# A change to a kernel

A Trainium2 kernel in raw Bass. Each change is traced through the code before it is run; then its result is given, and at the end why.

## The inputs

From the reference program:

~~~python
D_MODEL = 1024
BATCH = 1
SEQ = 512
DEPTH = 1
CHUNK = 64
Q_BLOCK = 128
EPS = 1e-6
GLA_HEADS = 4
GLA_DK = D_MODEL // 2 // GLA_HEADS
GLA_DV = D_MODEL // GLA_HEADS
GLA_GATE_RANK = 16
GLA_GATE_TEMP = 16.0
DSA_HEADS = 8
DSA_HEAD_DIM = 128
IDX_HEADS = 8
IDX_DIM = 64
TOPK_MAX = 256
N_GROUPS = 4
EXPERTS_PER_GROUP = 8
N_EXPERTS = N_GROUPS * EXPERTS_PER_GROUP
TOP_K_EXPERTS = 2
EXPERT_HIDDEN = D_MODEL // 2
GLA_QK_W = GLA_HEADS * GLA_DK
GLA_V_W = GLA_HEADS * GLA_DV
DSA_W = DSA_HEADS * DSA_HEAD_DIM
IN_SPLITS = (GLA_QK_W, GLA_QK_W, GLA_V_W, GLA_GATE_RANK, GLA_V_W,
             DSA_W, DSA_W, DSA_W, IDX_HEADS * IDX_DIM, IDX_DIM, IDX_HEADS,
             D_MODEL, D_MODEL)
IN_WIDTH = sum(IN_SPLITS)
kernel_name = "hybrid_gla_dsa_hiermoe_block"
_drawn_inputs = setup_inputs
def setup_inputs(seed: int = 0) -> dict:
    key = jax.random.key(seed)
    ks = jax.random.split(key, 24)
    f32 = jnp.float32
    L, D, F = DEPTH, D_MODEL, EXPERT_HIDDEN
    def nrm(k, shape, scale):
        return jax.random.normal(k, shape, f32) * scale
    return {
        "x": nrm(ks[0], (BATCH, SEQ, D), 1.0),
        "norm1_g": 1.0 + nrm(ks[1], (L, D), 0.05),
        "w_in": nrm(ks[2], (L, D, IN_WIDTH), D ** -0.5),
        "gla_w_a2": nrm(ks[3], (L, GLA_GATE_RANK, GLA_QK_W), GLA_GATE_RANK ** -0.5),
        "gla_b_a": nrm(ks[4], (L, GLA_QK_W), 0.02),
        "gla_norm_g": 1.0 + nrm(ks[5], (L, GLA_DV), 0.05),
        "dsa_q_norm_g": 1.0 + nrm(ks[6], (L, DSA_HEAD_DIM), 0.05),
        "dsa_k_norm_g": 1.0 + nrm(ks[7], (L, DSA_HEAD_DIM), 0.05),
        "idx_k_ln_g": 1.0 + nrm(ks[8], (L, IDX_DIM), 0.05),
        "idx_k_ln_b": nrm(ks[9], (L, IDX_DIM), 0.02),
        "w_branch_gla": nrm(ks[10], (L, GLA_V_W, D), GLA_V_W ** -0.5),
        "w_branch_dsa": nrm(ks[11], (L, DSA_W, D), DSA_W ** -0.5),
        "w_out": nrm(ks[12], (L, D, D), D ** -0.5),
        "norm2_g": 1.0 + nrm(ks[13], (L, D), 0.05),
        "w_router_group": nrm(ks[14], (L, D, N_GROUPS), D ** -0.5),
        "b_router_group": nrm(ks[15], (L, N_GROUPS), 0.01),
        "w_router_expert": nrm(ks[16], (L, D, N_EXPERTS), D ** -0.5),
        "b_router_expert": nrm(ks[17], (L, N_EXPERTS), 0.01),
        "w_exp_gate": nrm(ks[18], (L, N_EXPERTS, D, F), D ** -0.5),
        "w_exp_up": nrm(ks[19], (L, N_EXPERTS, D, F), D ** -0.5),
        "w_exp_down": nrm(ks[20], (L, N_EXPERTS, F, D), F ** -0.5),
    }
def setup_inputs(seed=0):
    import zlib
    import numpy as np
    out = dict(_drawn_inputs(seed))
    spreads = {}
    factors = {'gla_b_a': 5.175,
     'dsa_q_norm_g': 3.841,
     'dsa_k_norm_g': 3.947,
     'idx_k_ln_b': 3.817,
     'b_router_group': 31.508,
     'b_router_expert': 5.509}
    for name, (base, spread) in spreads.items():
        noise = np.random.default_rng([zlib.crc32(name.encode()), seed]).standard_normal(out[name].shape)
        drawn = base * np.exp(spread * noise) if base else spread * noise
        out[name] = __import__('jax').numpy.asarray(drawn.astype(out[name].dtype))
    for name, factor in factors.items():
        out[name] = (out[name] * factor).astype(out[name].dtype)
    return out
~~~

## The kernel

This version passes the check below. Parts that the changes do not touch are left out, as marked.

~~~python
from contextlib import ExitStack
import numpy as np
import concourse.bass as bass
from concourse import mybir
ALU = mybir.AluOpType
ACT = mybir.ActivationFunctionType
F32 = mybir.dt.float32
F32R = mybir.dt.float32r
BF16 = mybir.dt.bfloat16
I32 = mybir.dt.int32
U32 = mybir.dt.uint32
AX = mybir.AxisListType.X
P = 128
CHUNK = 64
# ... lines 15 to 17 left out
TOP_E = 2
SLOTS = 48
WIDE = 64
NEG = -1.0e30
TAKEN = -3.0e38
PIECE = 4096
# ... lines 24 to 26 left out
    def did(self, instruction):
        instruction.then_inc(self.sem, 1)
        self.n += 1
        return self.n
    def settle(self, n=None):
        self.eng.wait_ge(self.sem, self.base + (self.n if n is None else n))
def encoder_block(nc, x, norm1_g, w_in, gla_w_a2, gla_b_a, gla_norm_g, dsa_q_norm_g, dsa_k_norm_g,
# ... lines 34 to 36 left out
    _, S, D = x.shape
# ... lines 38 to 43 left out
    ID = idx_k_ln_g.shape[1]
    G = w_router_group.shape[2]
    NE = w_router_expert.shape[2]
# ... lines 47 to 50 left out
    T = S // P
    K = D // P
# ... lines 53 to 63 left out
    PAIRS_E = NE // 2
# ... lines 65 to 71 left out
    x2_rows = nc.dram_tensor("x2_rows", (S, D), F32).ap()
# ... lines 73 to 77 left out
    with ExitStack() as ctx:
        def sem(name):
            return ctx.enter_context(nc.semaphore(name))
        def sb(name, shape, dt=F32):
            return ctx.enter_context(nc.sbuf_tensor(name, shape, dt))
# ... lines 83 to 100 left out
        bank = [ctx.enter_context(nc.psum_tensor(f"bank{i}", [P, 512], F32)) for i in range(8)]
        def piece(i, n=1, words=None, off=0):
            return arena[:, i * PIECE + off:i * PIECE + off + (words or n * PIECE - off)]
        def piece_r(i, words=PIECE, off=0):
# ... lines 105 to 107 left out
        PAIR = PIECE // 2
# ... lines 109 to 125 left out
        x2T = piece(9).rearrange("p (k t) -> p k t", k=K)
# ... lines 127 to 129 left out
        def m2(off, words):
            return work[:, off:off + words]
# ... lines 132 to 146 left out
        gnorm = m2(3840, DV)
        prob = [m2(512 * i, 512) for i in range(4)]
        probT = [m2(2048 + 512 * i, 512) for i in range(2)]
        mtmp = [m2(512 * i, 512) for i in range(2)]
        squares = m2(0, 512)
# ... lines 152 to 157 stand in the diff
        cnt, more, xinc, mbase = [piece(9, words=NE, off=(MORE + T + i) * NE) for i in range(4)]
        assert (MORE + T + 4) * NE <= 1024
        ring = (1, 2, 3, 0, 5, 7, 4)
        R = len(ring)
        w_place = [piece(i).rearrange("p (k f) -> p k f", k=K) for i in ring]
# ... lines 163 to 166 left out
        def both_of(e):
            i, j = ring[2 * e % R], ring[(2 * e + 1) % R]
            a, b = min(i, j), max(i, j)
            both = arena[:, a * PIECE:(b + 1) * PIECE].rearrange("p (q w) -> p q w", w=PIECE)[:, ::(b - a), :]
            return both.rearrange("p q (k f) -> p q k f", k=K), int(i > j)
        def product_bank(e):
            return bank[{1: 6, NE - 1: 4}.get(e, 0)]
# ... lines 174 to 180 left out
        hTe = [m2(512 * i, 512).rearrange("p (k s) -> p k s", k=K) for i in range(2)]
# ... lines 182 to 188 left out
        ident = sb("ident", [P, P])
        before = sb("before", [P, P], BF16)
        ones_b = sb("ones_b", [P, P], BF16)
        chunk_of = sb("chunk_of", [P, 2])
        one = sb("one", [P, 1])
        eps = sb("eps", [P, 1])
# ... lines 195 to 201 stand in the diff
        tok_iota = sb("tok_iota", [P, S])[:, :]
        g1c = sb("g1c", [P, K])
# ... lines 204 to 218 left out
        g2c = sb("g2c", [P, K])
# ... lines 220 to 223 left out
        m_ms = sb("m_ms", [P, 1])
        slot_no = sb("slot_no", [P, WIDE])
# ... lines 226 to 231 stand in the diff
        lg = sb("lg", [P, T, 8])
        tg = sb("tg", [P, T, G])
# ... lines 234 to 239 left out
        rk = sb("rk", [P, TOP_E, T])
# ... lines 241 to 246 left out
        idx_pair = sb("idx_pair", [P, PAIRS_E], I32)
# ... lines 248 to 269 left out
        wgu_loaded = [sem(f"wgu_loaded{i}") for i in range(R)]
# ... lines 271 to 274 left out
        N_IQ, N_GQ, N_GK, N_GV, N_GR, N_Q, N_DV, N_SA, N_END = [
# ... lines 276 to 287 left out
        def quarter(kind, q):
            at = pair_places(q // 2)[kind == w_hi]
            i, off = at // 2, at % 2 * PAIR
# ... lines 291 to 318 left out
        COMB_BANKS = (2, 3, 6)
        COPIED = {3: 0, TILES - 1: 4}
# ... lines 321 to 327 stand in the diff
            return 16 * (e // 3 + 3)
        def combined_in(e):
# ... lines 330 to 352 left out
        def _(sp):
# ... lines 354 to 370 left out
            with nc.allow_non_contiguous_dma(reason="a few narrow columns, once"):
# ... lines 372 to 375 left out
                sp.dma_start(router_b[:, 0:G], b_router_group[0].partition_broadcast(P)).then_inc(small, 16)
                sp.dma_start(router_b[:, G:G + NE], b_router_expert[0].partition_broadcast(P)).then_inc(small, 16)
                sp.dma_start(g2c[:, :], norm2_g[0].rearrange("(k p) -> p k", p=P)).then_inc(small, 16)
                sp.dma_start(g2w[:, :], norm2_g[0].rearrange("(p k) -> p k", k=K)).then_inc(small, 16)
                sp.dma_start(wr[:, :, 0:G], w_router_group[0].rearrange("(k p) n -> p k n", p=P)).then_inc(small, 16)
# ... lines 381 to 422 left out
            CHUNKS = slice(0, K), slice(0, K // 2), slice(K // 2, K)
            def load(u, ks=CHUNKS[0]):
                if u // 2 < 2:
                    src = wud_first if u % 2 else wgd_first
                else:
                    src = wud if u % 2 else wgd
                sp.dma_start(w_place[u % R][:, ks, :], src[u // 2][:, ks, :]).then_inc(wgu_loaded[u % R], 16)
            def load_both(e, ks, u):
                sp.dma_start(w_place[2 * e % R][:, ks, :], wgd[e][:, ks, :]).then_inc(wgu_loaded[u % R], 16)
                sp.dma_start(w_place[(2 * e + 1) % R][:, ks, :], wud[e][:, ks, :]).then_inc(wgu_loaded[u % R], 16)
            sp.wait_ge(s["mix_ready"], K)
# ... lines 434 to 445 left out
            load(5, CHUNKS[2])
            sp.wait_ge(s["x_out_ready"], T + 2)
            load_down_half(2, 0)
            sp.wait_ge(s["x_out_ready"], T + 3)
            load_down_half(2, 1, slice(0, 1))
# ... lines 451 to 460 stand in the diff
                load(R, slice(2 * i, 2 * i + 2))
                load(R + 1, slice(2 * i, 2 * i + 2))
            sp.wait_ge(s["gu_ready"], 1)
            load(R, slice(6, K))
            load(R + 1, slice(6, K))
            sp.wait_ge(s["gu_part"], 4)
            load(R + 2, CHUNKS[1])
            load(R + 3, CHUNKS[1])
            sp.wait_ge(s["gu_ready"], 2)
# ... lines 470 to 476 stand in the diff
                    if e < NE - 3:
                        load(2 * e + 2)
                    if e == NE - 2:
                        load_both(e, CHUNKS[1], 2 * e)
                        load_both(e, CHUNKS[2], 2 * e + 1)
# ... lines 482 to 490 left out
            sp.wait_ge(s["gu_ready"], NE - 3)
# ... lines 492 to 514 left out
        def _(pe):
            mm, tr = nc.tensor.matmul, nc.tensor.transpose
# ... lines 517 to 605 left out
            def index_logits(u):
                i, h = u // IH + 1, u % IH
                n, half = (i + 1) * P, slice(h % 2 * ID, h % 2 * ID + ID)
# ... lines 609 to 653 left out
            def pair_kv(t, two):
# ... lines 655 to 661 left out
                for h in (2 * two, 2 * two + 1):
                    for c in range(2):
                        rows = slice(c * CHUNK, (c + 1) * CHUNK)
# ... lines 665 to 668 left out
            def pair_out(t):
# ... lines 670 to 672 left out
                for h in range(GH):
                    for c in range(2):
                        rows = slice(c * CHUNK, (c + 1) * CHUNK)
# ... lines 676 to 778 left out
            def x2_transposes(t, hf):
                pe.wait_ge(s["x2_ready"], T * hf + t + 1)
                if t >= 1:
                    pe.wait_ge(s["x2T_ready"], T * hf + t)
                for k in range(4):
                    last = tr(bank[hf][:, k * P:(k + 1) * P], x2[:, t, (4 * hf + k) * P:(4 * hf + k + 1) * P],
                              ident[:, :])
                last.then_inc(s["x2T_ps"], 1)
            def router_logits(t, hf):
                pe.wait_ge(s["x2T_ready"], T * hf + t + 1)
# ... lines 789 to 798 stand in the diff
                    pe.wait_ge(s["placed"], t)
                for j in range(t + 1):
                    last = mm(bank[2][:, t * NE:(t + 1) * NE], (before if j == t else ones_b)[:, :],
# ... lines 802 to 815 stand in the diff
                hf, t = divmod(n, T)
                m, w = ((mix_hi, wout_hi[hf]), (mix_lo, wout_hi[hf]), (mix_hi, wout_lo[hf]))[i]
                first, last_one = i == PASSES[hf][0], i == PASSES[hf][-1]
                if n >= 4 and first:
                    pe.wait_ge(s["x2_ready"], n - 3)
                if i == LOW_MIX and n == 0:
                    pe.wait_ge(s["mix_lo_ready"], K)
                for k in ks:
                    if t == 0 and first:
                        pe.wait_ge(s["wout_hi_ready"], K * hf + k + 1)
                        if hf == 0:
                            pe.wait_ge(s["mix_hi_ready"], k + 1)
                    if t == 0 and i == LOW_W:
                        pe.wait_ge(wout_lo_ready[hf], k + 1)
                    last = mm(bank[4 + n % 4][:, :], m[:, k, t, :], w[:, k, :],
                              start=(first and k == 0), stop=(last_one and k == K - 1))
                if last_one and K - 1 in ks:
                    last.then_inc(s["x_out_ready"], 1)
                if i == LOW_MIX and t == T - 1:
                    last.then_inc(s["low_mix_used"], 1)
                return last
# ... lines 837 to 846 left out
            FRONT, BACK = range(K // 2), range(K // 2, K)
# ... lines 848 to 853 left out
            out_pass(T, LOW_W, BACK)
            out_pass(T + 1, LOW_W, BACK)
            out_pass(T, HIGH, range(K))
            out_pass(T + 2, LOW_W, BACK)
# ... lines 858 to 870 stand in the diff
                if t < T - 1:
                    pe.wait_ge(s["sel_ready"], t + 1)
# ... lines 873 to 892 stand in the diff
            first_rows(T - 2, range(4, K))
            for j in range(T):
# ... lines 895 to 904 stand in the diff
                    for k in range(TOP_E):
                        for half in range(2):
                            last = mm(bank[2][half * WIDE:(half + 1) * WIDE, 0:2 * NE], in_slot[:, t, k, :],
# ... lines 908 to 910 left out
            def gather_transposes(b, done, ks=range(K)):
                for k in ks:
                    last = tr(bank[4 + k // 4 * 3][:, k % 4 * P:(k % 4 + 1) * P],
# ... lines 914 to 929 stand in the diff
                last.then_inc(done, 1)
            def down(onto, halves, q, done):
                for k in range(F // P):
                    for hf in range(2):
                        half = (hf + q) % 2
                        last = mm(onto[half * WIDE:(half + 1) * WIDE, :], hidT[:, k % 2, k // 2, :],
                                  halves[k // 2][:, k % 2, hf * 512:(hf + 1) * 512], start=(k == 0), stop=(k == F // P - 1))
                last.then_inc(done, 1)
            def combine_tile(onto, picked, hi, lo, t, done):
                mm(onto, picked[:, t * P:(t + 1) * P], hi, start=True, stop=False)
                mm(onto, picked[:, t * P:(t + 1) * P], lo, start=False, stop=True).then_inc(done, 1)
# ... lines 941 to 968 left out
            def product(e):
                gate, up = 2 * e, 2 * e + 1
                up_loaded = wgu_loaded[up % R], wgu_loads(up)
                pe.wait_ge(wgu_loaded[gate % R], wgu_loads(gate))
# ... lines 973 to 979 stand in the diff
                pe.wait_ge(xg_loaded[p % 2], 16 * ((p + 1) // 2))
                gather_transposes(p % 2, s["xg_T"], ks)
# ... lines 982 to 984 left out
            def down_of(e):
                pe.wait_ge(s["hidT_ready"], e + 1)
                pe.wait_ge(wdn_loaded[e % 3], wdn_loads(e))
# ... lines 988 to 994 stand in the diff
                transposes_of(e)
                next_rows(1, range(e * K // 2, (e + 1) * K // 2))
# ... lines 997 to 1011 left out
            with pe.If(n_more > 0):
                pe.wait_ge(s["x_added"], TILES * (PAIRS_E - 1))
                pe.wait_ge(s["y_lo_ready"], 2 * NE)
                with pe.Fori(0, n_more) as t:
# ... lines 1016 to 1018 left out
                    pe.wait_ge(s["he_ready"], t + (NE + 1))
# ... lines 1020 to 1034 left out
        def _(act):
# ... lines 1036 to 1038 left out
            def square_rows(i, t):
                act.wait_ge(x_loaded[t], 16)
                A(xn[:, t, :], x_sb[:, t, :], ACT.Square, scale=float(D) ** -0.5,
                  accum_out=ms[:, t:t + 1]).then_inc(s["ms_ready"], 1)
# ... lines 1043 to 1048 left out
            done = [1]
            def split_hi(upto):
                while done[0] <= min(upto, Q_END - 1):
# ... lines 1052 to 1055 left out
                    A(quarter(w_hi, q), quarter(w_raw, q), ACT.Copy).then_inc(s["whi_ready"], 1)
# ... lines 1057 to 1067 left out
            A(wsm_hi, wsm, ACT.Copy).then_inc(s["wsm_hi_ready"], 1)
# ... lines 1069 to 1076 left out
            for c in range(4):
# ... lines 1078 to 1080 left out
                A(qiT[:, c, ADMITTED], bank[n % 2][:, ADMITTED], ACT.Copy).then_inc(acc_free[n % 2], 1)
# ... lines 1082 to 1087 left out
            def evict_tokens(n, first, dst, func=ACT.Copy):
                half, t = divmod(n - first, T)
                act.wait_ge(s["acc_ready"], n + 1)
                A(dst[:, t, half * BLK:(half + 1) * BLK], bank[n % 2][:, :], func).then_inc(acc_free[n % 2], 1)
# ... lines 1092 to 1136 left out
            for j in range(2 * H):
# ... lines 1138 to 1144 left out
                A(sq_hi[j % 2], sq[j % 2], ACT.Copy).then_inc(s["qk_sq_ready"], 1)
# ... lines 1146 to 1172 left out
            def hi_of(dst, src, k, done_):
                A(dst[:, k], src[:, k], ACT.Copy).then_inc(s[done_], 1)
            act.wait_ge(s["AT_ready"], 2 * T)
            def exps(u):
                n = (u % T + 1) * P
                act.wait_ge(s["lmax_ready"], u + 1)
                A(prob[u % 4][:, 0:n], prob[u % 4][:, 0:n], ACT.Exp, bias=nmx[:, u:u + 1],
                  scale=float(HD) ** -0.5, accum_out=psm[:, u:u + 1]).then_inc(s["prob_ready"], 1)
            def evict_probT(u):
# ... lines 1182 to 1185 left out
                A(probT[u % 2][:, 0:n], bank[4 + u % 2][:, 0:n], ACT.Copy).then_inc(s["pT_evicted"], 1)
            def evict_head(h):
                act.wait_ge(s["av_done"], T * (h + 1))
                A(BT[:, h, :], bank[6 + h % 2][:, :], ACT.Copy).then_inc(s["BT_ready"], 1)
# ... lines 1190 to 1206 left out
            for f in range(K):
                split_hi(Q_P + 2 * f + 5)
                if f >= 1:
                    act.wait_ge(s["mix_ready"], f)
                    hi_of(mix_hi, mixT, f - 1, "mix_hi_ready")
            act.wait_ge(s["AT_used"], 1)
            for hf in range(2):
# ... lines 1214 to 1216 left out
                if hf == 0:
                    act.wait_ge(s["f_ready"], K)
                    act.wait_ge(s["mix_ready"], K)
                    hi_of(mix_hi, mixT, K - 1, "mix_hi_ready")
            rows = x2_rows.rearrange("(t p) d -> p t d", p=P)
            def mean_square_of_x2(t, hf):
                act.wait_ge(s["x2_ready"], T * hf + t + 1)
                if t or hf:
                    act.wait_ge(s["h2_ms"], T * hf + t + hf)
                A(squares, x2[:, t, hf * BLK:(hf + 1) * BLK], ACT.Square, scale=float(D) ** -0.5,
                  accum_out=(ms if hf else ms_first)[:, t:t + 1]).then_inc(s["h2_ms"], 1)
            def root_of_x2(t):
                act.wait_ge(s["h2_ms"], T + t + 2)
                A(ms[:, t:t + 1], ms[:, t:t + 1], ACT.Sqrt, bias=ms_first[:, t:t + 1]).then_inc(s["h2_rs"], 1)
            def evict_x2T(t, hf):
                act.wait_ge(s["x2T_ps"], T * hf + t + 1)
                A(x2T[:, 4 * hf:4 * hf + 4, t * P:(t + 1) * P],
                  bank[hf][:, :].rearrange("p (k t) -> p k t", k=4), ACT.Copy).then_inc(s["x2T_ready"], 1)
# ... lines 1235 to 1238 left out
            act.dma_start(rows[:, :, 0:BLK], x2[:, :, 0:BLK]).then_inc(s["x2_stored"], 16)
            for t in range(T):
                evict_x2T(t, 0)
            for t in range(T):
                act.wait_ge(s["x2_ready"], T + t + 1)
# ... lines 1244 to 1249 stand in the diff
            A(wt[:, 1, :], wt[:, 1, :], ACT.Exp).then_inc(s["exps_out"], 1)
            def high_parts(onto, b, q, done):
                for hf in range(2):
                    half = (hf + q) % 2
                    rows = slice(half * WIDE, (half + 1) * WIDE)
                    A(y_hi[b][hf][rows, :], onto[rows, :], ACT.Copy).then_inc(done, 1)
            act.wait_ge(s["slot_sc_ready"], 1)
            def silu(e):
                act.wait_ge(s["gu_ready"], e + 1)
# ... lines 1259 to 1273 left out
            with act.If(n_more > 0):
                act.wait_ge(s["comb_ps"], TILES * (PAIRS_E - 1))
                with act.Fori(0, n_more) as t:
                    act.wait_ge(s["m_xg"], t * 16 + 16)
                    A(m_scratch[0:WIDE, :], xg[0][0:WIDE, :], ACT.Square, scale=float(D) ** -0.5,
                      accum_out=m_ms[0:WIDE, :]).then_inc(s["m_sq"], 1)
                    act.wait_ge(s["m_sq"], t + 1)
                    A(m_ms[0:WIDE, :], m_ms[0:WIDE, :], ACT.Sqrt, bias=eps[0:WIDE, 0:1]).then_inc(s["m_root"], 1)
                    act.wait_ge(s["gu_ready"], t + (NE + 1))
# ... lines 1283 to 1289 left out
            for i, (j, b) in enumerate(COPIED.items()):
                hf, t = divmod(j, T)
                act.wait_ge(s["comb_ps"], TILES * (PAIRS_E - 1) + j + 1)
                A(x2[:, t, hf * BLK:(hf + 1) * BLK], bank[b][:, :], ACT.Copy).then_inc(s["act_s"], 1)
# ... lines 1294 to 1298 left out
        def _(dve):
# ... lines 1300 to 1304 left out
            def norm_rows(i, t):
# ... lines 1306 to 1308 left out
                V.tensor_scalar(xn[:, t, :], x_sb[:, t, :], rs[:, t:t + 1], None, ALU.mult).then_inc(s["xn_ready"], 1)
# ... lines 1310 to 1331 left out
            V.tensor_scalar(wiT[0:IH, :], bank[6][ID + 32:ID + 32 + IH, :], float(ID) ** -0.5 * float(IH) ** -0.5,
                            None, ALU.mult).then_inc(s["small_evicted"], 1)
# ... lines 1334 to 1428 left out
            for n in range(N_GR, N_Q):
                half, t = divmod(n - N_GR, T)
# ... lines 1431 to 1496 left out
            for f in range(K):
# ... lines 1498 to 1505 left out
                V.tensor_tensor(mixT[:, f], mixT[:, f], by_token_tile(mtmp[f % 2]), ALU.add).then_inc(s["mix_ready"], 1)
# ... lines 1507 to 1516 left out
            def add(n):
                hf, t = divmod(n, T)
                dve.wait_ge(s["x_out_ready"], n + 1)
# ... lines 1520 to 1530 stand in the diff
                                       ALU.mult, ALU.add).then_inc(s["lg_taken"], 1)
                dve.wait_ge(s["lg_taken"], t + 1)
# ... lines 1533 to 1536 left out
            def choose_experts(t):
# ... lines 1538 to 1546 left out
                st.did(V.tensor_tensor(oh[:, :, t, :], eio[:, :].unsqueeze(1).to_broadcast([P, TOP_E, NE]),
                                       i8[:, t, 0:TOP_E].unsqueeze(2).to_broadcast([P, TOP_E, NE]), ALU.is_equal))
                st.settle()
                V.tensor_tensor(mask_b[:, t, :], oh[:, 0, t, :], oh[:, 1, t, :], ALU.add)\
                    .then_inc(s["maskb_ready"], 1)
# ... lines 1552 to 1562 stand in the diff
                                                      oh[:, k, t, 0:2].unsqueeze(2).to_broadcast([P, 2, WIDE]),
                                                      ALU.is_equal, ALU.mult))
                    st.settle()
                    V.tensor_tensor(first_sel[:, t], first_sel[:, t], second_sel[:, t], ALU.add)\
                        .then_inc(s["last_sel_ready"], 1)
                    for k in range(TOP_E):
                        st.did(V.tensor_tensor(tok_of[:, :, k].rearrange("p t q e -> p t e q"),
                                               oh[:, k].rearrange("p t (e q) -> p t e q", q=2),
# ... lines 1571 to 1585 stand in the diff
                add(n)
            add(T)
            for t in range(1, T):
# ... lines 1589 to 1599 left out
            choose_experts(T - 1)
            st.did(V.tensor_tensor(tg[:, :, :], lg[:, :, 0:G], v8[:, :, 0:1].to_broadcast([P, T, G]), ALU.subtract))
            st.did(V.tensor_tensor(wt[:, 1, :], top_e[:, :, 1], top_e[:, :, 0], ALU.subtract))
# ... lines 1603 to 1615 stand in the diff
            st.did(V.reduce_sum(gw[:, :], tg[:, :, :], AX))
            dve.wait_ge(s["exps_out"], 2)
            st.did(V.tensor_scalar(wt[:, 0, :], wt[:, 1, :], 1.0, None, ALU.add))
# ... lines 1619 to 1622 left out
            st.settle()
            st.did(V.tensor_tensor(wt[:, 1, :], wt[:, 1, :], wt[:, 0, :], ALU.mult))
            st.settle()
# ... lines 1626 to 1631 stand in the diff
                                       bank[1][(1 - half) * WIDE:(2 - half) * WIDE, 0:PAIRS_E], float(S), None, ALU.add))
            st.did(V.tensor_copy(entry[:, :, :, 1].bitcast(F32), wt[:, :, :]))
            st.did(V.memset(tok_more[:, :], float(S)))
            dve.wait_ge(s["counts_ready"], 1)
# ... lines 1636 to 1690 left out
            def low_part(onto, b, q, hf, done):
                half = (hf + q) % 2
                rows = slice(half * WIDE, (half + 1) * WIDE)
                V.tensor_tensor(y_lo[b][hf][rows, :], onto[rows, :], y_hi[b][hf][rows, :].bitcast(F32), ALU.subtract)\
                    .then_inc(done, 1)
            def gated(e):
# ... lines 1697 to 1699 left out
                V.scalar_tensor_tensor(hid, up_half(e), slot_sc[:, 1, e:e + 1], silu_g,
                                       ALU.mult, ALU.mult).then_inc(s["hid_ready"], 1)
# ... lines 1702 to 1708 left out
            dve.wait_ge(s["xg_T"], 2)
# ... lines 1710 to 1713 left out
            for e in range(2, NE - 2):
                p, q = divmod(e, 2)
                gated(e)
                if p + 1 < PAIRS_E:
                    dve.wait_ge(s["xg_T"], p + 2)
# ... lines 1719 to 1767 left out
        def _(pool):
            Q = nc.gpsimd
            st = Steps(pool, s["pool_s"])
            def step(instruction):
                st.did(instruction)
                st.settle()
            Q.memset(eps[:, :], EPS).then_inc(s["setup_done"], 1)
            Q.memset(wsm[:, :, :], 0.0).then_inc(s["setup_done"], 1)
# ... lines 1776 to 1798 left out
            Q.memset(bias0[0:CHUNK, CHUNK:P], NEG).then_inc(s["bias_ready"], 1)
# ... lines 1800 to 1806 left out
            Q.tensor_copy(quarter(w_hi, 0), quarter(w_raw, 0)).then_inc(s["whi_ready"], 1)
# ... lines 1808 to 1831 left out
            Q.tensor_tensor(wr[:, :, :], wr[:, :, :], g2c[:, :].unsqueeze(2).to_broadcast([P, K, G + NE]), ALU.mult)\
                .then_inc(s["small_w_ready"], 1)
# ... lines 1834 to 1845 left out
            Q.tensor_tensor(gate_w[GATE_HI_AGAIN:GATE_HI_AGAIN + RANK + 1, :], wa2[0:RANK + 1, :],
                            gate_w[GATE_HI:GATE_HI + RANK + 1, :].bitcast(F32), ALU.subtract)\
                .then_inc(s["small_w_ready"], 1)
            pool.wait_ge(s["small_w_ready"], 2)
# ... lines 1850 to 1872 left out
                    head_lo("BT", (v - 3) // 2)
            head_lo("AT", K - 1)
# ... lines 1875 to 1880 stand in the diff
                Q.tensor_tensor(wout_lo[1][:, k, :], wout_sb[1][:, k, :], wout_hi[1][:, k, :].bitcast(F32),
                                ALU.subtract).then_inc(wout_lo_ready[1], 1)
            pool.wait_ge(s["table_zero"], 16)
            def scatter(entries, k, t, end, done):
                pool.indirect_dma_start(
                    out=row_token, out_offset=bass.IndirectOffsetOnAxis(ap=entries[:, k, t:t + 1], axis=0),
                    in_=entry[:, k, t, :], in_offset=None, bounds_check=end - 1, oob_is_err=False)\
                    .then_inc(done, 16)
            def spread(columns, choice, t):
                return Q.tensor_tensor(columns[:, t], in_slot[:, t, choice, :].unsqueeze(1).to_broadcast([P, 2, WIDE]),
# ... lines 1891 to 1896 stand in the diff
                Q.tensor_tensor(first_sel[:, t], first_sel[:, t], second_sel[:, t], ALU.add)\
                    .then_inc(s["sel_ready"], 1)
            pool.wait_ge(s["idx_ready"], 1)
            pool.wait_ge(s["x2_stored"], 16 * (T + 1))
            def gather(sl, tokens, done):
                pool.indirect_dma_start(
# ... lines 1903 to 1909 stand in the diff
                if p == 2:
                    pool.wait_ge(s["own_ready"], 2)
                gather(p % 2, idx_pair[:, p:p + 1], xg_loaded[p % 2])
            pool.wait_ge(s["own_ready"], 1)
            n_more = pool.value_load(own_i[0:1, MORE:MORE + 1], min_val=0, max_val=MORE)
            with pool.If(n_more > 0):
                pool.wait_ge(s["xg_T"], PAIRS_E)
# ... lines 1917 to 1920 left out
                pool.wait_ge(s["scattered_more"], 16 * TOP_E * T)
                for t in range(MORE):
                    with pool.If(n_more > t):
                        if t >= 1:
                            pool.wait_ge(s["xg_T"], PAIRS_E + t)
# ... lines 1926 to 1950 left out
~~~

## The check

Each version is built for the chip and then run in the instruction-level simulator with its race detector on. The run must end, and the outputs must be finite and agree with the reference within bounds. A version can fail by a data race, a semaphore race, a deadlock, NaN or inf, wrong values, a read of memory that it has not written, or a refusal by the build. The simulator fills memory that was never written with NaN and refuses most reads of bytes that still belong to an earlier tile. The race detector takes semaphore waits and drains, with what follows from them, as order. Queue order serves between TensorE's matmuls and transposes, except in the row-tile case below; on another engine it does not order a compute instruction's write after an earlier compute instruction's read, whatever the distance. It also counts as data races, when nothing orders them, two engines on one PSUM bank and 32-partition quadrant, reads included; two matmuls from different row tiles of one tiling mode into one bank and quadrant; and two Pool instructions in which different Q7 cores both read or both write the same 16 partitions, the cores being counted from each operand's start partition. A wait on an engine's compute instruction covers its earlier compute instructions. Most reads of SBUF or PSUM bytes last written under another tensor's name are refused, padding included.

## Change 1, to the kernel above

~~~diff
--- before.py
+++ after.py
@@ -152,6 +152,9 @@
         le = m2(3584, T * NE).rearrange("p (t e) -> p t e", t=T)
         oh = m2(3584 + T * NE, TOP_E * T * NE).rearrange("p (k t e) -> p k t e", k=TOP_E, t=T)
         pen = m2(3584 + 3 * T * NE, TOP_E * NE).rearrange("p (k e) -> p k e", k=TOP_E)
+        wr_wide = m2(512, K * WIDE).rearrange("p (k n) -> p k n", k=K)
+        lgT = [m2(1024 + P * t, P) for t in range(T)]
+        LOGITS = slice(2 * P, 2 * P + G + NE)
         own = piece(9, words=MORE * NE, off=0).rearrange("p (m e) -> p m e", m=MORE)
         base_of = piece(9, words=T * NE, off=MORE * NE).rearrange("p (t e) -> p t e", t=T)
         first_sel, second_sel = [m2(at, T * P).rearrange("p (t q r) -> p t q r", t=T, q=2) for at in (1536, 2048)]
@@ -195,7 +198,7 @@
         no_token = sb("no_token", [P, MORE, 2], I32)
         bias = [bias0, sb("bias1", [P, 2 * P]), bias2, sb("bias3", [P, 4 * P])]
         in_slot = bias[3][:, :].rearrange("p (t k r) -> p t k r", t=T, k=TOP_E)
-        tok_of = m2(2560, T * TOP_E * NE).rearrange("p (t k q e) -> p t k q e", t=T, k=TOP_E, q=2)
+        tok_of = piece(9, words=T * TOP_E * NE, off=1024).rearrange("p (t k q e) -> p t k q e", t=T, k=TOP_E, q=2)
         silu_g = bias[1][:, :]
         hid = bias[3][:, 0:256]
         hidT = bias[3][:, 256:512].rearrange("p (c h s) -> p c h s", c=2, h=2)
@@ -226,6 +229,7 @@
         tok_less = sb("tok_less", [P, T])
         wr = sb("wr", [P, K, G + NE])
         entry = sb("entry", [P, TOP_E, T, 2], I32)
+        fold = sb("fold", [P, G + NE])
         eio = sb("eio", [P, NE])
         gio = sb("gio", [P, NE])
         tio = sb("tio", [P, MORE])
@@ -321,7 +325,7 @@
         ADDED = [j for j in range(TILES) if j not in COPIED]
         def last_added(j):
             return TILES * (PAIRS_E - 1) + ADDED.index(j) + 1
-        LOTS = {5: 2, R: 4, R + 1: 4, R + 2: 2, R + 3: 2, 2 * NE - 4: 2, 2 * NE - 3: 2, 2 * NE - 2: 2, 2 * NE - 1: 2}
+        LOTS = {5: 2, R: 4, R + 1: 4, R + 2: 2, R + 3: 2, R + 4: 2, R + 5: 2, 2 * NE - 4: 2, 2 * NE - 3: 2, 2 * NE - 2: 2, 2 * NE - 1: 2}
         def wgu_loads(u):
             return 16 * sum(LOTS.get(v, 1) for v in range(u % R, u + 1, R))
         def wdn_loads(e):
@@ -451,10 +455,9 @@
             sp.wait_ge(s["x_out_ready"], 2 * T)
             load_down_half(2, 1, slice(1, 2))
             load(6)
-            sp.wait_ge(s["lg_ps"], T)
+            sp.wait_ge(s["lg_ps"], 2 * T)
             load_down_half(1, 1)
             sp.wait_ge(s["xg_T"], 1)
-            sp.wait_ge(s["idx_ps"], 1)
             load_down_half(0, 1)
             for i in range(3):
                 sp.wait_ge(s["gu_part"], i + 1)
@@ -470,7 +473,14 @@
             load(R + 2, CHUNKS[2])
             load(R + 3, CHUNKS[2])
             for e in range(4, NE - 1):
-                if e > 4:
+                if e == 5:
+                    sp.wait_ge(s["gu_part"], 5)
+                    load(R + 4, CHUNKS[1])
+                    load(R + 5, CHUNKS[1])
+                    sp.wait_ge(s["gu_ready"], 3)
+                    load(R + 4, CHUNKS[2])
+                    load(R + 5, CHUNKS[2])
+                if e > 5:
                     sp.wait_ge(s["gu_ready"], e - 2)
                     if e < NE - 2:
                         load(2 * e + 1)
@@ -789,10 +799,14 @@
                 if t >= 1 and hf == 0:
                     pe.wait_ge(s["lg_taken"], t)
                 for k in range(4 * hf, 4 * hf + 4):
-                    last = mm(bank[3][:, 0:G + NE], x2T[:, k, t * P:(t + 1) * P], wr[:, k, :],
-                              start=(k == 0), stop=(k == K - 1))
+                    rows = slice(k % 2 * WIDE, (k % 2 + 1) * WIDE)
+                    last = mm(bank[3][rows, 0:P], wr_wide[:, k, :], x2T[:, k, t * P:(t + 1) * P],
+                              start=(k < 2), stop=(k >= K - 2))
                 if hf == 1:
                     last.then_inc(s["lg_ps"], 1)
+            def fold_logits(t):
+                pe.wait_ge(s["h2_rs"], 2 * t + 1)
+                mm(bank[3][:, LOGITS], lgT[t], fold[:, :], start=True, stop=True).then_inc(s["lg_ps"], 1)
             def ranks(t):
                 pe.wait_ge(s["maskb_ready"], t + 1)
                 if t >= 1:
@@ -802,14 +816,13 @@
                               mask_b[:, j, :], start=(j == 0), stop=(j == t))
                 last.then_inc(s["rank_ready"], 1)
             def tokens_of_slots(t):
-                pe.wait_ge(s["placed"], t + 1)
                 for k in range(TOP_E):
                     for q in range(2):
                         last = mm(bank[1][q * WIDE:(q + 1) * WIDE, 0:PAIRS_E], in_slot[:, t, k, :], tok_of[:, t, k, q, :],
                                   start=(t == 0 and k == 0), stop=(t == T - 1 and k == TOP_E - 1))
                 if t == T - 1:
                     last.then_inc(s["idx_ps"], 1)
-            pe.wait_ge(s["small_w_ready"], 1)
+            pe.wait_ge(s["small_w_ready"], 6)
             HIGH, LOW_MIX, LOW_W = 0, 1, 2
             PASSES = (HIGH, LOW_MIX, LOW_W), (LOW_MIX, LOW_W, HIGH)
             def out_pass(n, i, ks):
@@ -858,13 +871,16 @@
             x2_transposes(0, 1)
             out_pass(T + 3, LOW_W, BACK).then_inc(s["low_w_used"], 1)
             both_logits(0)
-            out_pass(T + 1, HIGH, range(K))
+            out_pass(T + 1, HIGH, FRONT)
+            fold_logits(0)
+            out_pass(T + 1, HIGH, BACK)
             out_pass(T + 2, HIGH, FRONT)
             x2_transposes(1, 1)
             out_pass(T + 2, HIGH, BACK)
             both_logits(1)
             ranks(0)
             out_pass(T + 3, HIGH, FRONT)
+            fold_logits(1)
             x2_transposes(2, 1)
             out_pass(T + 3, HIGH, BACK)
             def first_rows(t, ks=range(K)):
@@ -873,20 +889,24 @@
                 else:
                     pe.wait_ge(s["last_sel_ready"], 1)
                 if t == 0:
-                    pe.wait_ge(s["x2_ready"], 2 * T if K - 1 in ks else T + 1)
+                    pe.wait_ge(s["x2_ready"], 2 * T if max(ks) >= 4 else T + 1)
                 for k in ks:
                     last = mm(bank[4 + k // 4 * 3][:, k % 4 * P:(k % 4 + 1) * P], x2[:, t, k * P:(k + 1) * P],
                               first_sel[:, t].rearrange("p q r -> p (q r)"),
                               start=(t == 0 and k % 4 == 0), stop=(t == T - 1), skip_group_check=True)
                 if t == T - 1:
-                    last.then_inc(s["xg_T"], 1)
+                    last.then_inc(s["xg_T"] if K - 1 in ks else s["counts_ready"], 1)
             both_logits(T - 2)
+            first_rows(0, range(2))
+            fold_logits(T - 2)
+            x2_transposes(T - 1, 1)
             ranks(T - 3)
-            x2_transposes(T - 1, 1)
-            first_rows(0, range(4))
+            first_rows(0, range(2, 4))
             both_logits(T - 1)
+            first_rows(0, range(4, 6))
+            fold_logits(T - 1)
+            first_rows(0, range(6, K))
             ranks(T - 2)
-            first_rows(0, range(4, K))
             first_rows(1)
             first_rows(T - 2, range(4))
             ranks(T - 1)
@@ -895,10 +915,8 @@
                 last = mm(bank[3][:, 0:NE], ones_b[:, :], mask_b[:, j, :],
                           start=(j == 0), stop=(j == T - 1))
             last.then_inc(s["counts_ready"], 1)
-            first_rows(T - 1)
-            pe.wait_ge(s["placed"], T)
-            for t in range(T):
-                tokens_of_slots(t)
+            first_rows(T - 1, range(4))
+            first_rows(T - 1, range(4, K))
             def slot_scales():
                 pe.wait_ge(s["rsg_ready"], 1)
                 for t in range(T):
@@ -914,16 +932,17 @@
                               xg[b].rearrange("p (q k) -> p k q", k=K)[:, k, :], ident[:, :])
                 if K - 1 in ks:
                     last.then_inc(done, 1)
-            def gate_up(onto, both, q, done, parts=(), second_lot=None):
-                for k in range(K):
-                    if k in parts:
-                        last.then_inc(s["gu_part"], 1)
+            def gate_up(onto, both, q, done, parts=(), second_lot=None, ks=range(K)):
+                for k in ks:
                     if k == K // 2 and second_lot is not None:
                         pe.wait_ge(*second_lot)
                     for hf in range(2):
                         last = mm(onto[hf * WIDE:(hf + 1) * WIDE, :], hTe[q][:, k, :],
                                   both[:, :, k, hf * HALF:(hf + 1) * HALF], start=(k == 0), stop=(k == K - 1))
-                last.then_inc(done, 1)
+                    if k + 1 in parts:
+                        last.then_inc(s["gu_part"], 1)
+                if K - 1 in ks:
+                    last.then_inc(done, 1)
             def hidden_transposes(done):
                 for c in range(2):
                     last = tr(bank[5][:, c * P:(c + 1) * P], hid.rearrange("p (q c) -> p c q", c=2)[:, c, :], ident[:, :])
@@ -973,7 +992,7 @@
                 if e < NE - 2:
                     pe.wait_ge(*up_loaded)
                 pe.wait_ge(s["he_ready"], e + 1)
-                gate_up(product_bank(e), both_of(e)[0], e % 2, s["gu_ready"], {0: (2, 4, 6), 1: (4,)}.get(e, ()),
+                gate_up(product_bank(e), both_of(e)[0], e % 2, s["gu_ready"], (4,) if e in (1, 2) else (),
                         up_loaded if e >= NE - 2 else None)
             def next_rows(p, ks=range(K)):
                 pe.wait_ge(s["he_ready"], 2 * p)
@@ -988,7 +1007,16 @@
                 if e >= 1 and y_bank(e) is bank[1]:
                     pe.wait_ge(s["y_lo_ready"], 2 * e)
                 down(y_bank(e), [wdn_half(e, h) for h in range(2)], e % 2, s["y_ready"])
-            product(0)
+            for u in range(2):
+                pe.wait_ge(wgu_loaded[u], wgu_loads(u))
+            pe.wait_ge(s["last_sel_ready"], 2)
+            gate_up(product_bank(0), both_of(0)[0], 0, s["gu_ready"], (2, 4), ks=range(4))
+            pe.wait_ge(s["placed"], T)
+            pe.wait_ge(s["sel_ready"], T - 1)
+            for t in range(T):
+                tokens_of_slots(t)
+            pe.wait_ge(s["he_ready"], 1)
+            gate_up(product_bank(0), both_of(0)[0], 0, s["gu_ready"], (6,), ks=range(4, K))
             slot_scales()
             product(1)
             for e in range(2):
@@ -1244,6 +1272,8 @@
                 evict_x2T(t, 1)
                 act.dma_start(rows[:, t, BLK:D], x2[:, t, BLK:D]).then_inc(s["x2_stored"], 16)
                 mean_square_of_x2(t, 1)
+                act.wait_ge(s["lg_ps"], 2 * t + 1)
+                A(lgT[t], bank[3][:, 0:P], ACT.Copy).then_inc(s["h2_rs"], 1)
                 root_of_x2(t)
             act.wait_ge(s["exps_in"], 1)
             A(tg[:, :, :], tg[:, :, :], ACT.Exp).then_inc(s["exps_out"], 1)
@@ -1520,11 +1550,11 @@
                 V.tensor_tensor(x2[:, t, hf * BLK:(hf + 1) * BLK], bank[4 + n % 4][:, :],
                                 x2[:, t, hf * BLK:(hf + 1) * BLK], ALU.add).then_inc(s["x2_ready"], 1)
             def choose_group(t):
-                logits_ = bank[3][:, 0:G + NE]
-                dve.wait_ge(s["h2_rs"], t + 1)
+                logits_ = bank[3][:, LOGITS]
+                dve.wait_ge(s["h2_rs"], 2 * t + 2)
                 st.did(V.reciprocal(rs[:, t:t + 1], ms[:, t:t + 1]))
                 st.settle()
-                dve.wait_ge(s["lg_ps"], t + 1)
+                dve.wait_ge(s["lg_ps"], 2 * t + 2)
                 V.scalar_tensor_tensor(lg[:, t, 0:G], logits_[:, 0:G], rs[:, t:t + 1], router_b[:, 0:G],
                                        ALU.mult, ALU.add)
                 V.scalar_tensor_tensor(le[:, t, :], logits_[:, G:G + NE], rs[:, t:t + 1], router_b[:, G:G + NE],
@@ -1552,11 +1582,15 @@
             def place(t):
                 dve.wait_ge(s["rank_ready"], t + 1)
                 for k in range(TOP_E):
-                    st.did(V.tensor_tensor_reduce(out=pen[:, k, :], in0=bank[2][:, t * NE:(t + 1) * NE],
+                    last = V.tensor_tensor_reduce(out=pen[:, k, :], in0=bank[2][:, t * NE:(t + 1) * NE],
                                                   in1=oh[:, k, t, :], scale=1.0, scalar=0.0, op0=ALU.mult, op1=ALU.add,
-                                                  accum_out=rk[:, k, t:t + 1]))
-                st.settle()
-                if t == T - 1:
+                                                  accum_out=rk[:, k, t:t + 1])
+                    if t == T - 1 or k == 0:
+                        st.did(last)
+                if t < T - 1:
+                    last.then_inc(s["placed"], 1)
+                else:
+                    st.settle()
                     for k, sel in enumerate((first_sel, second_sel)):
                         st.did(V.scalar_tensor_tensor(sel[:, t], slot_no[:, :].unsqueeze(1).to_broadcast([P, 2, WIDE]),
                                                       rk[:, k, t:t + 1],
@@ -1571,15 +1605,17 @@
                                                tok_less[:, :].unsqueeze(2).unsqueeze(3).to_broadcast([P, T, PAIRS_E, 2]),
                                                ALU.mult))
                     st.settle()
-                for k in range(TOP_E):
-                    last = V.tensor_scalar(in_slot[:, t, k, :], slot_no[:, :], rk[:, k, t:t + 1], None, ALU.is_equal)
-                last.then_inc(s["placed"], 1)
+                    for k in range(TOP_E):
+                        last = V.tensor_scalar(in_slot[:, t, k, :], slot_no[:, :], rk[:, k, t:t + 1], None, ALU.is_equal)
+                    last.then_inc(s["placed"], 1)
+            def evict_quarter(q, c, g2):
+                return V.tensor_tensor(hTe[q][:, 4 * c:4 * c + 4, :],
+                                       bank[4 + 3 * c][:, :].rearrange("p (k s) -> p k s", k=4)[
+                                           :, :, q * WIDE:(q + 1) * WIDE],
+                                       g2[:, 4 * c:4 * c + 4].unsqueeze(2).to_broadcast([P, 4, WIDE]), ALU.mult)
             def evict_gathered(q, done, g2=g2w):
                 for c in range(2):
-                    last = V.tensor_tensor(hTe[q][:, 4 * c:4 * c + 4, :],
-                                           bank[4 + 3 * c][:, :].rearrange("p (k s) -> p k s", k=4)[
-                                               :, :, q * WIDE:(q + 1) * WIDE],
-                                           g2[:, 4 * c:4 * c + 4].unsqueeze(2).to_broadcast([P, 4, WIDE]), ALU.mult)
+                    last = evict_quarter(q, c, g2)
                 last.then_inc(done, 1)
             st.did(V.memset(lg[:, :, :], NEG))
             for n in range(T):
@@ -1603,13 +1639,11 @@
             st.settle()
             V.engine_nop().then_inc(s["exps_in"], 1)
             place(T - 1)
-            for q in range(2):
-                dve.wait_ge(s["xg_T"], 1)
-                evict_gathered(q, s["he_ready"], g2c)
-                if q == 0:
-                    dve.wait_ge(s["idx_ps"], 1)
-                    V.tensor_scalar(idx_pair[:, :], bank[1][:, 0:PAIRS_E], float(S), None, ALU.add)\
-                        .then_inc(s["idx_ready"], 1)
+            dve.wait_ge(s["counts_ready"], 2)
+            evict_quarter(0, 0, g2c).then_inc(s["last_sel_ready"], 1)
+            dve.wait_ge(s["xg_T"], 1)
+            evict_quarter(0, 1, g2c).then_inc(s["he_ready"], 1)
+            evict_gathered(1, s["he_ready"], g2c)
             st.did(V.tensor_tensor(rsg[:, :, :, 0, :], oh,
                                    rs[:, :].unsqueeze(1).unsqueeze(3).to_broadcast([P, TOP_E, T, NE]), ALU.mult))
             dve.wait_ge(s["exps_out"], 1)
@@ -1626,6 +1660,9 @@
             V.tensor_tensor(rsg[:, :, :, 1, :], rsg[:, :, :, 0, :],
                             wt[:, :, :].unsqueeze(3).to_broadcast([P, TOP_E, T, NE]), ALU.mult)\
                 .then_inc(s["rsg_ready"], 1)
+            dve.wait_ge(s["idx_ps"], 1)
+            V.tensor_scalar(idx_pair[:, :], bank[1][:, 0:PAIRS_E], float(S), None, ALU.add)\
+                .then_inc(s["idx_ready"], 1)
             st.did(V.tensor_scalar(tok_pair[:, 0, :], bank[1][:, 0:PAIRS_E], float(S), None, ALU.add))
             for half in range(2):
                 st.did(V.tensor_scalar(tok_pair[half * WIDE:(half + 1) * WIDE, 1, :],
@@ -1875,6 +1912,13 @@
             head_lo("BT", H - 1)
             split_lo(split, Q_P + 4)
             split_lo(Q_P + 4, Q_END)
+            pool.wait_ge(s["mix_ready"], K)
+            for half in range(2):
+                Q.tensor_copy(fold[half * WIDE:(half + 1) * WIDE, :],
+                              ident[half * WIDE:(half + 1) * WIDE, half * WIDE:half * WIDE + G + NE])\
+                    .then_inc(s["small_w_ready"], 1)
+            Q.memset(wr_wide[:, :, G + NE:WIDE], 0.0).then_inc(s["small_w_ready"], 1)
+            Q.tensor_copy(wr_wide[:, :, 0:G + NE], wr[:, :, :]).then_inc(s["small_w_ready"], 1)
             pool.wait_ge(wout_lo_ready[0], K)
             for k in range(K):
                 pool.wait_ge(s["wout_hi_ready"], K + k + 1)
@@ -1891,6 +1935,9 @@
                                        oh[:, choice, t, 0:2].unsqueeze(2).to_broadcast([P, 2, WIDE]), ALU.mult)
             for t in range(T - 1):
                 pool.wait_ge(s["placed"], t + 1)
+                for k in range(TOP_E):
+                    st.did(Q.tensor_scalar(in_slot[:, t, k, :], slot_no[:, :], rk[:, k, t:t + 1], None, ALU.is_equal))
+                st.settle()
                 for k, sel in enumerate((first_sel, second_sel)):
                     st.did(spread(sel, k, t))
                 st.settle()
@@ -1903,7 +1950,7 @@
                     out=xg[sl], out_offset=None, in_=x2_rows,
                     in_offset=bass.IndirectOffsetOnAxis(ap=tokens, axis=0),
                     bounds_check=S - 1, oob_is_err=False).then_inc(done, 16)
-            pool.wait_ge(s["lg_ps"], T)
+            pool.wait_ge(s["lg_ps"], 2 * T)
             for p in range(1, PAIRS_E):
                 if p >= 2:
                     pool.wait_ge(s["xg_T"], p - 1)
~~~

### Trace

**Step 1. The hunks.**
- 152: `wr_wide` takes words 512–1023 of `work` (K·WIDE = 8·64). `lgT[t]` takes 1024+128t, up to 1535. `LOGITS` is columns 256–291.
- 195: `tok_of` moves to `piece(9)`, words 1024–1279.
- 226: new `fold` [128, 36].
- 321, 470: loads R+4 and R+5 split in two lots, gated by `gu_part` 5 and `gu_ready` 3.
- 451, 1903: `lg_ps` waits become 2T; SP drops its `idx_ps` wait.
- 789: logits are computed transposed into `bank[3][rows, 0:P]`; `fold_logits` writes `bank[3][:, LOGITS]`.
- 802: `placed` wait leaves `tokens_of_slots`; `small_w_ready` 1 → 6.
- 858–895: TensorE reordering; the last `first_rows` is split, its first half incrementing `counts_ready`.
- 914–988: `gate_up` takes `ks`; product 0 is split around `tokens_of_slots`.
- 1244: ScalarE copies `bank[3][:, 0:P]` to `lgT[t]`, incrementing `h2_rs`.
- 1520–1626: VectorE waits doubled; `placed` fires earlier for t < 3; evictions by quarter; `idx_pair` later.
- 1875, 1891: Pool builds `fold`, `wr_wide`, and `in_slot` for t < 3.

**Step 2. The logits chain (T = 4, K = 8).** Even k writes partitions 0–63, odd k 64–127; `start=(k < 2)` opens each once. The Trainium skill, "PSUM — Partial Sum Buffer", makes groups in different quadrants of one bank independent, so both sums survive. `wr_wide` columns 36–63 are zero, so rows 36–63 hold zeros. `fold` rows 0–63 are `ident[0:64, 0:36]`, rows 64–127 `ident[64:128, 64:100]`; `lgT.T @ fold` adds both halves. Values are right.

Counts: TensorE gives `lg_ps` 2t+1 (logits) then 2t+2 (fold). ScalarE waits 2t+1, copies (`h2_rs` 2t+1), roots (2t+2). The fold waits 2t+1, VectorE waits 2t+2 on both. For t = 0: 1, 2; t = 3: 7, 8 = 2T, matching SP and Pool.

Does tile t+1 overwrite `bank[3]` during VectorE's read? `pe.wait_ge(s["lg_taken"], t)` runs at `hf == 0`, provided `both_logits` calls both halves; its body is left out. The fold's `start=True` clears bits only after both groups have stopped. ScalarE's next read needs `lg_ps` 2t+3, downstream of `lg_taken`. Closed by that wait.

Deadlock? `fold_logits(0)` needs ScalarE past `evict_x2T(0, 1)` and `mean_square_of_x2(0, 1)`; the first needs `x2_transposes(0, 1)`, issued earlier, the second `x2_ready` 5, which that transpose awaited too. `x2_transposes(3, 1)` waits `x2T_ready` 7, given before the copy of tile 2. No cycle.

**Step 3. `small_w_ready`.** The passing code shows two Pool increments and `pool.wait_ge(s["small_w_ready"], 2)`; four are added, 2 + 4 = 6. All come from Pool.

**Step 4. `wr_wide` over `mtmp[1]` (words 512–1023).** VectorE reads `mtmp[f % 2]` in the instruction that increments `mix_ready`; f = 7 gives 8. `pool.wait_ge(s["mix_ready"], K)` orders the overwrite. `squares` is words 0–511, `first_sel` starts at 1536, so neither meets `wr_wide` or `lgT`. `hTe[1]` (512–1023) is written after `counts_ready` 2, a TensorE increment later than all logits matmuls.

**Step 5. The new Pool instructions and Q7 cores.** The check counts two Pool instructions as racing when different cores, counted from each operand's start partition, both read or both write the same 16 partitions. "GPSIMD Engine Reference" warns that consecutive Pool instructions are no barrier between cores.

- half 0: `fold[0:64]` from `ident[0:64, 0:36]`; both start at partition 0, cores 0–3, their own partitions.
- half 1: `fold[64:128]` from `ident[64:128, 64:100]`; both start at partition 64, so by the check's count core 0 reads and writes partitions 64–79, core 1 80–95, core 2 96–111, core 3 112–127.
- next: `Q.memset(wr_wide[:, :, G + NE:WIDE], 0.0)` starts at partition 0, so core 4 writes 64–79, core 5 80–95, and so on.
- next: `Q.tensor_copy(wr_wide[:, :, 0:G + NE], wr[:, :, :])`, core 4 reads 64–79 of `wr` and writes 64–79 of `wr_wide`.

Is anything between half 1 and the memset? Each instruction carries `.then_inc(s["small_w_ready"], 1)`, but no `pool.wait_ge` or `st.settle()` follows before the last copy. The next wait, `pool.wait_ge(wout_lo_ready[0], K)`, comes after all four. So core 0 writes partitions 64–79 in one instruction and core 4 writes them in the next, unordered; reads pair up the same way between `ident` and `wr`. The bytes differ (`fold` against `work`), yet the rule as stated speaks of partitions, not bytes. The passing code's one printed Pool instruction with shifted partitions, the `gate_w[GATE_HI_AGAIN:...]` subtract, is followed at once by `pool.wait_ge(s["small_w_ready"], 2)`, a wait on itself, which fits that reading; the constants are left out. This suspicion stays open and fits the rule's wording.

**Step 6. `place` and `in_slot`.** For t < 3 VectorE's k = 1 reduce increments `placed`, covering k = 0. Pool waits `placed` t+1, reads `rk`, writes `in_slot`, settles, spreads. `ranks(t)` waits `placed` t before writing `bank[2]`, still after the reads. `pen[:, k]` is rewritten by `place(t+1)` after `rank_ready` t+2, which follows `placed` t+1. For `place(3)` the same chain holds. TensorE reads `in_slot` after `placed` 4 and `sel_ready` 3.

**Step 7. `tok_of` in `piece(9)`.** It overlaps `x2T` (k = 2, words 1024–1535). It is written in `place(3)` after `rank_ready` 4, issued after `both_logits(3)`, the last reader. `own` and `cnt` stay under 1024 by the assert. What SP's `load_down_half(0, 1)` overwrites is left out; the move of `tok_of` goes with the dropped `idx_ps` wait, and `xg_T` 1 remains.

**Step 8. `counts_ready`, `first_rows`.** TensorE gives 1 (counts), 2 (`bank[4]` done). `evict_quarter(0, 0)` reads `bank[4]` while TensorE writes `bank[7]`. `first_rows(0, range(2))` waits `x2_ready` 5 for `bank[4]`; `range(4, 6)` waits 8 for `bank[7]`. `start` falls on k = 0 and 4 only, with `bank[4]` and `bank[7]` untouched by interleaved work. `sel_ready` 1 needs `ranks(0)`, issued earlier.

**Step 9. Product 0.** It waits `last_sel_ready` 2 (both from VectorE), uses `hTe[0][:, 0:4]` into `bank[0]`; `tokens_of_slots` uses `bank[1]`, last read by `evict_x2T(3, 1)`. `gu_part`: 1, 2 (k = 1, 3), 3 (k = 5), 4 (e = 1), 5 (e = 2). Load 11 goes to place 4, load 12 to place 5, the weights of e = 2 (u = 4, 5); chunk 0–3 after `gu_part` 5, rest after `gu_ready` 3. `LOTS` gives 16·(1+2) = 48 and 16·(2+2) = 64, matching the DMA counts. Load 11 formerly came from `load(2 * e + 1)` at e = 5; load 12 from `load(2 * e + 2)`. Counts agree.

**Step 10. Forecast.** Semaphore counts, banks and values close on printed lines. The open point is Step 5: the half-1 `fold` copy starting at partition 64 beside full-width Pool writes with no wait, met on every schedule and earlier than the router work. It would be reported as a data race. If the detector also demands shared bytes, the version probably passes, subject to the unseen target of `load_down_half(0, 1)`.

Verdict before the run: it fails with a data race (chance of passing: 42 in 100).

### Result

The version failed with a data race.

~~~text
RaceCondition: Serialization hazard (Pool instruction with Q7 core 0 writing SBUF partitions 64-79 then Pool instruction with Q7 core 4 writing SBUF partitions 64-79): the earlier instruction is Pool instruction #169 and engine Pool is only synchronized with Pool instructions through #167 when the current instruction issues; two Q7 cores both reading, or both writing, the same 16 SBUF partitions at the same time can corrupt data and hang the Pool engine (seen on trn2 hardware). Make the Pool engine wait for the earlier instruction's completion before it issues the current one.
Earlier instruction:
I-9211 :  PL TensorCopy out=[dt.float32@fold_set+2304:[[36, 64], [1, 36]]] in=[dt.float32@ident_set+8256:[[128, 64], [1, 36]]]  update:S[small_w_ready]++1
Current instruction:
I-9212 :  PL Memset out=[dt.float32@work_set+548:[[4096, 128], [64, 8], [1, 28]]] mode=Const constant=0  update:S[small_w_ready]++1
~~~

## Trying a fix

Step 5 already found it. I-9211 is the second `fold` copy, from `ident[64:128, 64:100]`, in which core 0 writes partitions 64-79; I-9212 is the `wr_wide` memset, in which core 4 does. Pool is synchronized only through #167, so #169 needs a wait before the memset: `small_w_ready` 4.

~~~diff
--- before.py
+++ after.py
@@ -1918,4 +1918,5 @@
                               ident[half * WIDE:(half + 1) * WIDE, half * WIDE:half * WIDE + G + NE])\
                     .then_inc(s["small_w_ready"], 1)
+            pool.wait_ge(s["small_w_ready"], 4)
             Q.memset(wr_wide[:, :, G + NE:WIDE], 0.0).then_inc(s["small_w_ready"], 1)
             Q.tensor_copy(wr_wide[:, :, 0:G + NE], wr[:, :, :]).then_inc(s["small_w_ready"], 1)
~~~

Two earlier increments and the two `fold` copies make 4, so the wait covers both copies before any full-width instruction follows. The memset and the `wr` copy both start at partition 0 and keep each core on its own partitions. The count of two earlier increments rests partly on left-out lines, but TensorE's wait for 6 agrees with it. No wait cycle arises, as both copies are issued first. A later fault, in the router reordering or the unseen target of `load_down_half(0, 1)`, is the main risk. Chance of passing: 80 in 100.

The patched version passed the check.

The run confirms that one Pool wait at count 4 closes the reported hazard with `fold`, `wr_wide` and the rest of the change kept, though the patched version was not run on a chip. It cures the fault and gives up only the overlap of the two `fold` copies with the two full-width instructions. The two earlier increments are printed; that no further one comes before the copies rested partly on left-out lines. No other printed place needs the same wait.

## Why change 1 failed

The deciding rule is the check's and the message's: two Q7 cores may not both write, or both read, the same 16 partitions unordered, even in different tensors. Before the change these two Pool instructions did not exist, so nothing had to separate them. The `small_w_ready` increments signal completion, but order Pool itself only where it waits on them, directly or through another engine. The message reports corruption and hangs seen on trn2; this kernel was not run on a chip.

The trace in hindsight. The trace's forecast was right, and Step 5 decided it by naming the reported pair of instructions and cores. The result settles the doubt of Step 10: the detector does not demand shared bytes, since `fold` and `work` are different tensors. The read pairing of `ident` and `wr` was not reported; the wait in the patched version orders it too. Step 2 rested on the left-out `both_logits`, Step 7 on the left-out target of `load_down_half(0, 1)`, and Step 5's `gate_w` comparison on left-out constants; those lines stand unchanged in the patched version. The trace named no second fault, and the passing run showed none.

To carry over. When a change adds or moves a Pool compute instruction, count its Q7 cores from each operand's start partition and compare with the Pool instructions near it, a full-width one beside a shifted one included. If different cores both read, or both write, the same 16 partitions, look for a Pool wait, direct or through another engine, or an explicit Pool drain, that orders the later instruction after the earlier one's completion, even when the tensors differ.
